# A change to a kernel

A Trainium2 kernel in raw Bass. Each change is traced through the code before it is run; then its result is given, and at the end why.

## The inputs

From the reference program:

~~~python
D_MODEL = 1024
BATCH = 1
SEQ = 512
DEPTH = 1
N_META = 16
EPS = 1e-6
ATT_HEADS = 8
ATT_HEAD_DIM = 64
ATT_WIDTH = ATT_HEADS * ATT_HEAD_DIM
Q_BLOCK = 128
HGRN_HEADS = 8
HGRN_K = 128
HGRN_V = 128
HGRN_KEY_WIDTH = HGRN_HEADS * HGRN_K
HGRN_WIDTH = HGRN_HEADS * HGRN_V
HGRN_CHUNK = 64
N_GROUPS = 4
EXPERTS_PER_GROUP = 8
N_EXPERTS = N_GROUPS * EXPERTS_PER_GROUP
TOP_K = 2
EXPERT_FF = 512
MOE_BLOCK = 128
IN_SIZES = (ATT_WIDTH, ATT_WIDTH, ATT_WIDTH, ATT_HEADS, HGRN_KEY_WIDTH, HGRN_KEY_WIDTH, HGRN_WIDTH, HGRN_WIDTH, D_MODEL, D_MODEL)
IN_WIDTH = sum(IN_SIZES)
D_FF = 2816
FOURIER_GROUPS = 8
FOURIER_GROUP_DIM = 64
D_FOURIER = FOURIER_GROUPS * FOURIER_GROUP_DIM
D_SCONV = 512
SCONV_WIDTH = 3
DN_HEADS = 4
DN_HEAD_DIM = 128
D_DN = DN_HEADS * DN_HEAD_DIM
DN_CONV_WIDTH = 3
CHUNK = 64
N_BRANCH = 3
PROJ_SIZES = (D_FOURIER, 3 * D_SCONV, 3 * D_DN, D_DN, 2 * DN_HEADS, 2 * DN_HEADS, N_BRANCH * D_MODEL)
_drawn_inputs = setup_inputs
def setup_inputs(seed=0):
    out = dict(first_inputs(seed))
    for name, value in second_inputs(seed + 1).items():
        if name != "x":
            out[name + "_2"] = value
    return out
def setup_inputs(seed=0):
    import zlib
    import numpy as np
    out = dict(_drawn_inputs(seed))
    spreads = {}
    factors = {'hgrn_norm_w': 3.416, 'b_router_group': 6.093, 'b_router_expert': 4.662, 'dn_norm_2': 3.91}
    for name, (base, spread) in spreads.items():
        noise = np.random.default_rng([zlib.crc32(name.encode()), seed]).standard_normal(out[name].shape)
        drawn = base * np.exp(spread * noise) if base else spread * noise
        out[name] = jnp.asarray(drawn.astype(out[name].dtype))
    for name, factor in factors.items():
        out[name] = (out[name] * factor).astype(out[name].dtype)
    return out
~~~

## The kernel

This version passes the check below. Parts that the changes do not touch are left out, as marked.

~~~python
from contextlib import ExitStack
import numpy as np
import concourse.bass as bass
from concourse import mybir
F32 = mybir.dt.float32
F32R = mybir.dt.float32r
I32 = mybir.dt.int32
U32 = mybir.dt.uint32
ALU = mybir.AluOpType
ACT = mybir.ActivationFunctionType
AX = mybir.AxisListType.X
MUL, ADD, SUB, MAX = ALU.mult, ALU.add, ALU.subtract, ALU.max
D, NM, S, L = 1024, 16, 512, 528
# ... lines 14 to 34 left out
    at, n = {}, 0
    for name, w in widths.items():
        at[name] = n
# ... lines 38 to 75 left out
    for n, (r0, r1) in enumerate(FOLD):
# ... lines 77 to 85 left out
        self.sem, self.base, self.n, self.engine = sem, base, 0, engine
    def next(self):
        self.n += 1
        return self.sem
# ... lines 90 to 92 left out
    def at(self, n):
        return self.sem, self.base + n
    def last(self):
        return self.sem, self.base + self.n
class Signals:
# ... lines 98 to 121 left out
    def close(self, kept=()):
# ... lines 123 to 125 left out
        self.open = list(kept)
class K:
    def __init__(self, nc, a, out):
        self.nc, self.a, self.out = nc, a, out
        self.P, self.V, self.A, self.G, self.SP = nc.tensor, nc.vector, nc.scalar, nc.gpsimd, nc.sync
        self.sig = Signals(nc)
        self.ps = nc.alloc_psum_tensor("ps", [128, 8, 512], F32).ap()
# ... lines 133 to 147 left out
        self.sq, self.rb = sb("sq", [128, 2, L]), sb("rb", [128, L])
        self.fin, self.eps2 = sb("fing", [128, 2, 8]), sb("eps2", [128, 1])
        self.ones, self.eps, self.warm = sb("o1", [128, 128]), sb("eps", [128, 1]), sb("warm", [128, 1])
# ... lines 151 to 153 left out
    def both(self, name, shape, st=None):
        at = -(-self.nc.sbuf_base // 32) * 32
        x = st.enter_context(self.nc.sbuf_tensor(name, shape, F32)).ap() if st else self.sb(name, shape)
        return x, self.nc.alloc_sbuf_tensor_at(name + "r", shape, F32R, offset=at).ap()
    def at(self, name, shape, offset, dt=F32):
        return self.nc.alloc_sbuf_tensor_at(name, shape, dt, offset=offset).ap()
    def high(self, st, name):
        self.uh = st.enter_context(self.nc.sbuf_tensor(name, [128, 8, L], F32R)).ap()
    def mm(self, out, lhsT, rhs, start, stop):
        return self.P.matmul(out, lhsT, rhs, start=start, stop=stop, skip_group_check=True)
# ... lines 164 to 177 left out
    def give(self, banks, *values):
        for b in banks:
            self.until[b] = values
    def busy(self, b, n):
        self.take(b)
        for _ in range(n):
            self.mm(self.ps[:, b, 0:128], self.ones, self.ones, True, True)
# ... lines 185 to 253 left out
def split(r0, r1):
    return [(r0, r1)] if r1 - r0 <= 512 else [(0, HF), (HF, L)]
# ... lines 256 to 259 left out
def linear(k, b, w, x, r0, r1, first=None):
    for t in range(len(w)):
        if first:
            k.P.wait_ge(*first.at(t + 1))
        for j, (c0, c1) in enumerate(split(r0, r1)):
            ins = k.mm(k.ps[:w[t].shape[-1], b + j, 0:c1 - c0], w[t], x[:, t, c0:c1], t == 0, t == len(w) - 1)
    return ins
def linear3(k, b, w, xh, xl, r0, r1, first=None, at=0):
    wh, wl = w
    n = len(wh)
    for t in range(n):
        if first:
            k.P.wait_ge(*first.at(at + t + 1))
        for p, (w, x) in enumerate(((wh, xh), (wh, xl), (wl, xh))):
            for j, (c0, c1) in enumerate(split(r0, r1)):
                ins = k.mm(k.ps[:, b + j, 0:c1 - c0], w[t], x[t][:, c0:c1],
                           t == 0 and p == 0, t == n - 1 and p == 2)
    return ins
def beside3(k, parts, banks, ws, xh, xl, r0, r1, t):
    ins = []
    k.P.wait_ge(*parts.high.at(t + 1))
    for b, (wh, wl) in zip(banks, ws):
        for p, w in enumerate((wh, wl)):
            for j, (c0, c1) in enumerate(split(r0, r1)):
                k.mm(k.ps[:, b + j, 0:c1 - c0], w[t], xh[t][:, c0:c1], t == 0 and p == 0, False)
    k.P.wait_ge(*parts.low.at(t + 1))
    for b, (wh, wl) in zip(banks, ws):
        for j, (c0, c1) in enumerate(split(r0, r1)):
            i = k.mm(k.ps[:, b + j, 0:c1 - c0], wh[t], xl[t][:, c0:c1], False, t == 7)
        ins.append(i)
    return ins
def first3(k, W, parts, banks, ws, xh, xl, r0, r1):
    cols = list(enumerate(split(r0, r1)))
    k.P.wait_ge(*parts.high.at(1))
    for i, b in enumerate(banks):
        k.P.wait_ge(*W.cast.at(i + 1))
        for j, (c0, c1) in cols:
            k.mm(k.ps[:, b + j, 0:c1 - c0], ws[i][0][0], xh[0][:, c0:c1], True, False)
    k.P.wait_ge(*parts.low.at(1))
    for i, b in enumerate(banks):
        for j, (c0, c1) in cols:
            k.mm(k.ps[:, b + j, 0:c1 - c0], ws[i][0][0], xl[0][:, c0:c1], False, False)
    for i, b in enumerate(banks):
        k.P.wait_ge(*W.rest.at(i + 1))
        for j, (c0, c1) in cols:
            k.mm(k.ps[:, b + j, 0:c1 - c0], ws[i][1][0], xh[0][:, c0:c1], False, False)
def tiles(ap, n):
    return [ap[:, t, :] for t in range(n)]
class Norm:
    def __init__(self, k, r0, gathered=False):
        self.k, self.r0, self.n = k, r0, L - r0
        self.gathered = k.sig.dve("gathered") if gathered else None
        sig = k.sig
        self.square, self.sumsq, self.log, self.root = sig.act("square"), sig.pe("sumsq"), sig.act("log"), sig.act("root")
        self.scaled = sig.dve("scaled")
        self.sigs = [self.square, self.sumsq, self.log, self.root, self.scaled] + ([self.gathered] if gathered else [])
    def table_act(self):
        self.k.table(ACT.Ln)
    def square_act(self, x, m, *values):
        k = self.k
        if m == 0:
            self.table_act()
        after(k.A, *values)
        if m >= 2:
            k.A.wait_ge(*(self.gathered.at(max(m - 2, 1)) if self.gathered else self.sumsq.at(m - 1)))
        k.A.activation(k.sq[:, m % 2, self.r0:L], x[:, m, self.r0:L], ACT.Square).then_inc(self.square.next(), 1)
    def sum_pe(self, m):
# ... lines 327 to 329 left out
        k.P.wait_ge(*self.square.at(m + 1))
        for j, (c0, c1) in enumerate(split(self.r0, L)):
            ins = k.mm(k.ps[:, 6 + j, 0:c1 - c0], k.ones, k.sq[:, m % 2, c0:c1], m == 0, m == 7)
# ... lines 333 to 335 left out
    def gather_dve(self, m):
        k, c = self.k, slice(self.r0, L)
        acc = k.rb[:, 0:self.n]
        k.V.wait_ge(*self.square.at(m + 1))
        if m > 1:
# ... lines 341 to 352 stand in the diff
            k.busy(2 * (k.turn % 3), behind)
    def root_act(self, *values, sums=None):
        k, n = self.k, self.n
        src = k.wide(6) if n > 512 else k.ps[:, 6, 0:n]
        rb = k.rb[:, 0:n]
        k.table(ACT.Ln)
        after(k.A, *values)
        k.A.wait_ge(*(sums or self.sumsq.at(1 if self.gathered else 8)))
# ... lines 361 to 363 left out
        k.A.activation(rb, rb, ACT.Exp, scale=-0.5).then_inc(self.root.next(), 1)
# ... lines 365 to 369 left out
        k.V.scalar_tensor_tensor(out=out[:, m, self.r0:L], in0=x[:, m, self.r0:L], scalar=w[m],
                                 in1=k.rb[:, 0:self.n], op0=MUL, op1=MUL).then_inc(self.scaled.next(), 1)
    def high_act(self, parts, m):
        k, r0 = self.k, self.r0
        parts.high_act(k.uT[:, m, r0:L], k.uh[:, m, r0:L], self.scaled.at(m + 1))
    def low_dve(self, parts, m, *values):
        k, r0 = self.k, self.r0
        parts.low_dve(k.uT[:, m, r0:L], k.uh[:, m, r0:L], k.ul[:, m, r0:L], m, *values)
class Entry:
    def __init__(self, k, r0, gains, y, hi, lo, ahead):
        self.k, self.r0, self.n, self.gains, self.W = k, r0, L - r0, gains, ahead
        self.y, self.hi, self.lo = y, hi, lo
        sig = k.sig
        self.parts = Parts(k, "e")
        self.square, self.log, self.root = sig.act("square"), sig.act("log"), sig.act("root")
        self.gathered, self.sumsq = sig.dve("gathered"), sig.pe("sumsq")
        self.sigs = [self.parts.high, self.parts.low, self.square, self.gathered, self.sumsq, self.log, self.root]
    def high_act(self, m, added):
        k, c = self.k, slice(self.r0, L)
        k.A.wait_ge(*added.at(m + 1))
        k.A.activation(self.hi[:, m, c], k.hT[:, m, c], ACT.Copy, scale=self.gains[m]).then_inc(self.parts.high.next(), 1)
    def low_dve(self, m):
        k, c = self.k, slice(self.r0, L)
        k.V.wait_ge(*self.parts.high.at(m + 1))
        k.V.scalar_tensor_tensor(out=self.lo[:, m, c], in0=k.hT[:, m, c], scalar=self.gains[m],
                                 in1=self.hi[:, m, c].bitcast(F32), op0=MUL, op1=SUB).then_inc(self.parts.low.next(), 1)
    def square_act(self, m):
        k, c = self.k, slice(self.r0, L)
        k.A.activation(self.y[:, m, c], k.hT[:, m, c], ACT.Square).then_inc(self.square.next(), 1)
    def gather_dve(self, m):
        k, y, c = self.k, self.y, slice(self.r0, L)
        k.V.wait_ge(*self.square.at(m + 1))
        if m > 1:
            k.V.wait_ge(*self.gathered.at(m - 1))
        k.V.tensor_tensor(y[:, 0, c], y[:, 0, c], y[:, m, c], ADD).then_inc(self.gathered.next(), 1)
    def between_pe(self, t):
        pass
    def sum_pe(self):
# ... lines 408 to 410 left out
        k.P.wait_ge(*self.gathered.at(7))
        for j, (c0, c1) in enumerate(split(self.r0, L)):
            ins = k.mm(k.ps[:, b + j, 0:c1 - c0], k.ones, self.y[:, 0, c0:c1], True, True)
# ... lines 414 to 417 left out
        rb = k.rb[:, 0:n]
# ... lines 419 to 423 left out
        k.A.activation(rb, rb, ACT.Exp, scale=-0.5).then_inc(self.root.next(), 1)
class Split:
    def __init__(self, k, name):
        self.k, self.place, self.size, self.before = k, [], [], {}
        self.cast, self.rest, self.used = k.sig.act("cast" + name), k.sig.dve("rest" + name), k.sig.pe("used" + name)
# ... lines 429 to 440 left out
    def cast_act(self, i):
        if i < len(self.place):
            self.k.A.wait_ge(*self.k.there(self.place[i]))
            self.k.A.copy(self.halves(i)[0], self.part(i)).then_inc(self.cast.next(), 1)
    def rest_dve(self, i):
        if i < len(self.place):
            self.k.V.wait_ge(*self.cast.at(i + 1))
            high, low = self.halves(i)
            self.k.V.tensor_tensor(low, self.part(i), high.bitcast(F32), SUB).then_inc(self.rest.next(), 1)
    def ahead_act(self, i, d=2):
        j = self.cast.n
        while j <= min(i + d, len(self.place) - 1) and self.place[j] - len(self.k.order) < self.place[i]:
            self.cast_act(j)
            j += 1
        self.before[i] = j
    def ahead_dve(self, i):
        for j in range(self.rest.n, self.before[i]):
            self.rest_dve(j)
# ... lines 459 to 471 left out
        V, h = self.k.V, h.bitcast(F32)
# ... lines 473 to 476 left out
def setup(k):
# ... lines 478 to 488 left out
    k.V.memset(k.ones, 1.0).then_inc(k.set.next(), 1)
    k.V.memset(k.eps, EPS).then_inc(k.set.next(), 1)
    k.join(k.set, k.ld_vec)
class FirstNorm:
    def __init__(self, k):
        self.k, self.n = k, Norm(k, 0)
        self.parts = Parts(k, "u1")
    def act(self, W):
        k = self.k
        for m in range(8):
            self.n.square_act(k.hT, m, k.ld_h[m // 2].last())
        W.cast_act(0)
        W.cast_act(1)
        self.n.root_act()
        for m in range(8):
            self.n.high_act(self.parts, m)
    def pe(self):
        for m in range(8):
            self.n.sum_pe(m)
        self.k.busy(0, 12)
    def dve(self, read, W):
        k = self.k
        W.rest_dve(0)
        W.rest_dve(1)
        for m in range(10):
            if m < 8:
                self.n.scale_dve(k.hT, [k.vec["mix"][:, i:i + 1] for i in range(8)], k.uT, m, k.ld_h[m // 2].last())
            if m >= 2:
                self.n.low_dve(self.parts, m - 2, read.at(m - 1))
class Attention:
    TODO = [(p, j, q) for p in range(4) for j in range(2) for q in range(4)]
    def __init__(self, k, st, norm, parts, oaT):
        self.ahead = None
        self.k, self.norm, self.parts, self.oaT = k, norm, parts, oaT
# ... lines 523 to 526 left out
        self.prob, self.probT = sb("P", [128, 3, L]), sb("PT", [128, 3, 5, 128])
# ... lines 528 to 533 left out
        self.gate_dve, self.ones_set, self.k_out = sig.dve("gate"), sig.dve("ones"), sig.dve("k")
        self.top, self.recip, self.prob_out, self.turn_dve = (sig.dve(n) for n in ("top", "recip", "prob", "turn"))
        self.vd, self.vd_out, self.vturn = k.sq[:, 1, :], sig.act("vd"), sig.pe("vturn")
        self.c_row = [sig.pdma("c0"), sig.pdma("c1")]
        self.sigs = [self.value, self.o_out, self.turn_dve]
        self.W = Split(k, "a")
        k.lend(*k.both("amore", [128, 3, SLOT], st))
        self.bank = {}
# ... lines 542 to 547 left out
    def pe(self):
        k, P = self.k, self.k.P
        P.wait_ge(*k.ld_wf.last())
        self.bank["forget"] = b = k.pair()
        for t in range(8):
            P.wait_ge(*self.norm.scaled.at(t + 1))
            for j, (c0, c1) in enumerate(split(0, L)):
                ins = k.mm(k.ps[0:8, b + j, 0:HF], k.wf[:, t, :], k.uT[:, t, c0:c1], t == 0, t == 7)
# ... lines 556 to 567 left out
    def project_pe(self, p):
        k, W = self.k, self.W
# ... lines 570 to 572 left out
        linear3(k, b, w, uh, ul, NM, L, None if p else self.parts.low).then_inc(W.used.next(), 1)
# ... lines 574 to 583 left out
        P = k.P
# ... lines 585 to 592 left out
        k, P = self.k, self.k.P
# ... lines 594 to 607 left out
        k, P = self.k, self.k.P
# ... lines 609 to 616 left out
        k, P = self.k, self.k.P
# ... lines 618 to 631 left out
        k, A = self.k, self.k.A
# ... lines 633 to 638 left out
        A.activation(f1, f1, ACT.Exp, scale=-1.0).then_inc(g.next(), 1)
        A.wait_ge(*g.last())
        A.activation(f1, f1, ACT.Ln, bias=1.0).then_inc(g.next(), 1)
# ... lines 642 to 665 left out
        k, A, i = self.k, self.k.A, p % 2
        W = self.W
# ... lines 668 to 682 left out
        k, V = self.k, self.k.V
# ... lines 684 to 723 left out
        k, V, i = self.k, self.k.V, p % 2
# ... lines 725 to 744 left out
        self.part, self.chunk, self.bank = {}, {}, {}
    def load(self, W, m):
        k = self.k
        self.W = W
# ... lines 749 to 752 left out
        k, P = self.k, self.k.P
# ... lines 754 to 773 left out
        k, A, i = self.k, self.k.A, self.part[m]
# ... lines 775 to 784 left out
        k, V = self.k, self.k.V
# ... lines 786 to 792 left out
        V.scalar_tensor_tensor(out=k.hT[:, m, NM:L], in0=self.gt[:, m % 2, :], scalar=1.0,
                               in1=k.ps[:, self.bank["prod", m], :], op0=ADD, op1=MUL).then_inc(self.mixed.next(), 1)
# ... lines 795 to 806 left out
class Hgrn:
# ... lines 808 to 832 left out
        self.W, self.part = W, part
        self.bank = {}
# ... lines 835 to 869 left out
        k, W = self.k, self.W
        wh, wl = W.halves_pe(self.part[n, h])
        self.bank[n, h] = b = self.pair()
# ... lines 873 to 899 left out
        k, P, i = self.k, self.k.P, h % 2
# ... lines 901 to 924 left out
    def output_pe(self, h, beat):
        k, P, i, i3 = self.k, self.k.P, h % 2, h % 3
# ... lines 927 to 946 left out
        if beat == 6:
            self.bank["sum", h] = b = self.row()
            P.wait_ge(*self.o_sq.at(h + 1))
            k.mm(k.ps[:, b, :], k.ones, k.sq[:, 0, 0:S], True, True).then_inc(self.sum.next(), 1)
            k.give((b,), self.o_log.at(h + 1))
    def act(self):
        A, lbv = self.k.A, self.lbv
# ... lines 954 to 985 left out
        k, A, i, i3 = self.k, self.k.A, h % 2, h % 3
# ... lines 987 to 1009 left out
        k, A, i3, b = self.k, self.k.A, h % 3, self.bank["vturn", h]
# ... lines 1011 to 1014 left out
        A, i = self.k.A, h % 2
# ... lines 1016 to 1028 left out
        k, A, i = self.k, self.k.A, h % 2
# ... lines 1030 to 1032 left out
    def output_act(self, h, n):
        k, A, i = self.k, self.k.A, h % 2
        if n == 5:
            A.wait_ge(*self.o_out.at(h + 1))
            A.activation(k.sq[:, 0, 0:S], self.oo[:, i, :], ACT.Square).then_inc(self.o_sq.next(), 1)
    def root_act(self, h):
        k, A = self.k, self.k.A
# ... lines 1040 to 1043 left out
        rb = k.rb[:, 0:S]
# ... lines 1045 to 1047 left out
        A.activation(rb, rb, ACT.Exp, scale=-0.5).then_inc(self.root.next(), 1)
    def dve(self):
        k, V = self.k, self.k.V
# ... lines 1051 to 1080 left out
        k, V, W, i = self.k, self.k.V, self.W, h % 2
# ... lines 1082 to 1107 left out
        k, V, i = self.k, self.k.V, h % 2
# ... lines 1109 to 1159 left out
        k, V, i, i3 = self.k, self.k.V, h % 2, h % 3
# ... lines 1161 to 1181 left out
class MixOut:
    def __init__(self, k, st, oh, oh_at, gt, nrm, W):
        self.k, self.oh, self.oh_at, self.gt, self.nrm, self.W = k, oh, oh_at, gt, nrm, W
# ... lines 1185 to 1193 left out
        self.bank = {}
# ... lines 1195 to 1197 left out
        self.bank[i] = b = k.pair()
        linear3(k, b, w, tiles(xh, 8), tiles(xl, 8), r0, r0 + S, first).then_inc(self.W.used.next(), 1)
        k.give((b, b + 1), free)
    def pe(self):
# ... lines 1202 to 1215 left out
        k.P.wait_ge(*self.nrm.gathered.at(7))
# ... lines 1217 to 1231 left out
        k, A, W = self.k, self.k.A, self.W
# ... lines 1233 to 1257 left out
        k, V, W = self.k, self.k.V, self.W
# ... lines 1259 to 1353 left out
class Route:
    def __init__(self, k, st, mix, nxt):
        self.k, self.mix, self.norm, self.nxt = k, mix, mix.nrm, nxt
# ... lines 1357 to 1379 left out
        self.biased, self.gdiff, self.vdiff, self.both = (sig.dve(n) for n in ("biased", "gdiff", "vdiff", "both"))
# ... lines 1381 to 1386 left out
        self.bank = {}
    def pe(self):
        k, P = self.k, self.k.P
# ... lines 1390 to 1407 left out
        ins = k.mm(k.ps[:, b + 1, 0:32], k.ones, self.pre[:, 3, :], True, True)
# ... lines 1409 to 1434 left out
        A, ps, b = self.k.A, self.k.ps, self.bank["row", i]
# ... lines 1436 to 1439 left out
    def act(self):
        k, A = self.k, self.k.A
        norm, mix = self.norm, self.mix
        A.wait_ge(*mix.logits.at(8))
        A.wait_ge(*norm.gathered.at(6))
# ... lines 1445 to 1450 left out
        A.activation(self.rt, self.rt, ACT.Exp, scale=-0.5).then_inc(self.rooted.next(), 1)
# ... lines 1452 to 1471 left out
    def first_dve(self, out, eq, w):
        V, s, m = self.k.V, self.step, self.s[:, 3, 0:4]
# ... lines 1474 to 1478 left out
        V.tensor_tensor(out, eq, m.unsqueeze(2).to_broadcast(list(eq.shape)), ALU.is_equal).then_inc(s.next(), 1)
    def dve(self):
        k, V, mix, iota = self.k, self.k.V, self.mix, self.k.con["io"]
# ... lines 1482 to 1489 left out
        k, V, s = self.k, self.k.V, self.step
# ... lines 1491 to 1525 left out
        V.scalar_tensor_tensor(out=ee, in0=oh[:, 0], scalar=-BIG, in1=ee, op0=MUL, op1=ADD).then_inc(s.next(), 1)
# ... lines 1527 to 1549 left out
        k, V, s = self.k, self.k.V, self.step
# ... lines 1551 to 1555 left out
    def place_dve(self):
        k, V, s = self.k, self.k.V, self.step
# ... lines 1558 to 1576 left out
        V.tensor_tensor_scan(end, k.ones[:, 0:32], nob, 0.0, MUL, ADD).then_inc(s.next(), 1)
# ... lines 1578 to 1585 left out
        V.scalar_tensor_tensor(out=f(6), in0=f(9), scalar=-64.0, in1=f(6), op0=MUL, op1=ADD).then_inc(s.next(), 1)
# ... lines 1587 to 1593 left out
        V.scalar_tensor_tensor(out=f(11), in0=f(11), scalar=NE - 1.0, in1=f(7), op0=ADD, op1=SUB).then_inc(s.next(), 1)
        V.wait_ge(*s.last())
        V.scalar_tensor_tensor(out=f(10), in0=f(9), scalar=1.0, in1=f(11), op0=ALU.min, op1=MUL).then_inc(s.next(), 1)
# ... lines 1597 to 1624 left out
class Experts:
    def __init__(self, k, st, route, more, free, nxt, ahead):
        self.nxt, self.ahead = nxt, ahead
# ... lines 1628 to 1630 left out
        both = k.both("rmore", [128, more, SLOT], st)
        used = k.at("rused", [128, 1, SLOT], 100032), k.at("rusedr", [128, 1, SLOT], 100032, F32R)
# ... lines 1633 to 1646 left out
        self.x_out, self.silu, self.y_act, self.high = sig.act("exout"), sig.act("silu"), sig.act("ey"), sig.act("eyhigh")
        self.prod, self.h_out, self.y_dve, self.low = sig.dve("eprod"), sig.dve("ehout"), sig.dve("ey"), sig.dve("eylow")
        self.ones, self.added, self.split = sig.dve("eones"), sig.dve("eadded"), sig.dve("esplit")
# ... lines 1650 to 1698 left out
    def to_pe(self, n):
        k, b, (q, m) = self.k, self.bank("to", n), divmod(n, 8)
        k.take(b)
        if m == 0:
            k.P.wait_ge(*self.low.at(q + 2 if q == NE // 2 - 1 else q + 1))
            k.P.wait_ge(*self.ones.at(q + 1))
# ... lines 1705 to 1740 left out
    def act(self):
        k, A = self.k, self.k.A
        self.rows_act(0)
        for e in range(NE + 1):
# ... lines 1745 to 1757 left out
            if e:
# ... lines 1759 to 1764 left out
                if e > NE - 2:
                    A.wait_ge(*self.y_act.at(e))
                    A.copy(self.yh[q % 2][p:p + 64, 0:512], self.yb[q % 2][p:p + 64, 0:512]).then_inc(self.high.next(), 1)
                elif p:
                    A.wait_ge(*self.y_dve.at(e))
                    A.wait_ge(*self.y_act.at(e))
# ... lines 1771 to 1774 left out
        k, A = self.k, self.k.A
# ... lines 1776 to 1814 left out
    def first_rest_dve(self):
        k, V = self.k, self.k.V
        y, yh, yl = (x[1][0:64] for x in (self.yb, self.yh, self.yl))
        V.wait_ge(*self.y_dve.at(NE - 1))
        V.tensor_copy(yh[:, 512:1024], y[:, 512:1024]).then_inc(self.split.next(), 1)
        V.wait_ge(*self.split.last())
        V.wait_ge(*self.high.at(NE // 2))
        V.tensor_tensor(yl, y, yh.bitcast(F32), SUB).then_inc(self.low.next(), 1)
    def second_rest_dve(self):
# ... lines 1824 to 1827 left out
        V.tensor_copy(yh[:, 512:1024], out).then_inc(self.split.next(), 1)
        V.wait_ge(*self.split.last())
        V.tensor_tensor(yl[:, 512:1024], out, yh[:, 512:1024].bitcast(F32), SUB).then_inc(self.y_dve.next(), 1)
# ... lines 1831 to 1960 left out
class BlockEnd:
    def __init__(self, k):
# ... lines 1963 to 1973 left out
        self.sigs = [self.small, self.gathered, self.scale_h, self.mhigh, self.mlow, self.msum, self.mlog, self.mroot,
                     self.square, self.sumsq, self.log, self.root, self.mean, self.rlog, self.rroot, self.rsum,
                     self.parts.high, self.parts.low, k.ld_m2]
# ... lines 1977 to 1983 left out
    def meta_dve(self):
        k, V, x = self.k, self.k.V, self.k.hT[:, :, 0:NM]
        y = k.sq[:, 0, 0:8 * NM].rearrange("p (a c) -> p a c", a=8)
        V.wait_ge(*k.ld_m2.at(16))
        V.tensor_tensor(y, x, x, MUL).then_inc(self.small.next(), 1)
    def meta_pe(self):
# ... lines 1990 to 1992 left out
        for m in range(8):
            ins = k.mm(k.ps[:, 7, 0:NM], k.ones, k.sq[:, 0, NM * m:NM * m + NM], m == 0, m == 7)
# ... lines 1995 to 2003 left out
    def act(self, added, W):
# ... lines 2005 to 2007 left out
        for m in range(8):
            A.wait_ge(*added.at(4 * NE - 7 + m))
            A.activation(k.uh[:, m, NM:L], k.hT[:, m, NM:L], ACT.Copy, scale=k.fin[:, 1, m:m + 1]).then_inc(
                self.parts.high.next(), 1)
            if m == 3:
                k.table(ACT.Ln)
                W.cast_act(3)
            if m >= 3:
                self.square_act(m - 3)
        for m in range(5, 8):
            self.square_act(m)
    def square_act(self, m):
        k = self.k
        k.A.activation(self.squares[:, m, :], k.hT[:, m, NM:L], ACT.Square).then_inc(self.square.next(), 1)
    def dve(self, exp, W):
# ... lines 2023 to 2031 left out
        for i in range(3):
            W.rest_dve(i)
        add(2)
        for m in range(1, 8):
# ... lines 2036 to 2038 left out
            if m >= 3:
                self.gather_dve(m - 3)
            if m == 5:
                W.rest_dve(3)
        for m in range(5, 8):
            self.gather_dve(m)
    def gather_dve(self, m):
        k, V = self.k, self.k.V
        sq, w = self.squares[:, m, :], k.fin[:, 0, m:m + 1]
        V.wait_ge(*self.square.at(m + 1))
        if m:
            V.wait_ge(*self.gathered.at(m))
            V.scalar_tensor_tensor(out=self.acc, in0=sq, scalar=w, in1=self.acc, op0=MUL, op1=ADD).then_inc(
                self.gathered.next(), 1)
        else:
            V.tensor_scalar(self.acc, sq, w, None, MUL).then_inc(self.gathered.next(), 1)
    def low_dve(self, m):
        k = self.k
        k.V.wait_ge(*self.parts.high.at(m + 1))
        k.V.scalar_tensor_tensor(out=self.lo[:, m, NM:L], in0=k.hT[:, m, NM:L], scalar=k.fin[:, 1, m:m + 1],
                                 in1=k.uh[:, m, NM:L].bitcast(F32), op0=MUL, op1=SUB).then_inc(self.parts.low.next(), 1)
    def pe(self, exp):
        self.exp = exp
        self.k.busy(0, 8)
# ... lines 2063 to 2069 left out
    def sum_pe(self):
        k = self.k
        k.take(6)
        k.P.wait_ge(*self.gathered.at(8))
        k.mm(k.ps[:, 6, :], k.ones, self.acc, True, True).then_inc(self.sumsq.next(), 1)
# ... lines 2075 to 2087 left out
    def mean_pe(self):
# ... lines 2089 to 2091 left out
        k.mm(k.ps[:, b, :], k.ones, self.squares[:, 0, :], True, True).then_inc(self.mean.next(), 1)
        k.give((b, b + 1), self.rlog.at(1))
    def late_act(self):
        k, r = self.k, self.k.sq[:, 0, 0:S]
# ... lines 2096 to 2100 left out
    def late_dve(self, m):
        k, h = self.k, self.k.hT[:, m, NM:L]
        k.V.wait_ge(*self.rroot.at(1))
        k.V.scalar_tensor_tensor(out=h, in0=h, scalar=k.vec["fin"][:, m:m + 1], in1=k.sq[:, 0, 0:S], op0=MUL,
# ... lines 2105 to 2140 left out
class Ffn:
    NT = [8, 8, 6]
    def __init__(self, k, st, name, r0, norm, W, w_fi, w_fo, g1, nxt, free):
# ... lines 2144 to 2152 left out
        self.post = Norm(k, r0, True)
# ... lines 2154 to 2158 left out
        self.sigs = [self.added] if nxt is None else [self.added, nxt.parts.low, nxt.gathered, nxt.square]
# ... lines 2160 to 2183 left out
    def give(self, b, value):
        self.k.give((b, b + 1) if self.r0 == 0 else (b,), value)
    def first_pe(self):
# ... lines 2187 to 2192 left out
        for t in range(8):
            norm.between_pe(t)
            if t == 0:
                ws = [self.W.columns(i) for i in range(3)]
                first3(k, self.W, norm.parts, banks, ws, uh, ul, self.r0, L)
            else:
                ins = beside3(k, norm.parts, banks, ws, uh, ul, self.r0, L, t)
# ... lines 2200 to 2223 left out
    def pe(self):
# ... lines 2225 to 2228 left out
        for g in range(3):
# ... lines 2230 to 2244 left out
            for m in range(4 if g == 2 and not self.nxt else 8):
# ... lines 2246 to 2248 left out
                hs = [(8 * g + x) % 10 for x in range(nt)]
                linear3(k, b, w, [self.hh[:, x, :] for x in hs], [self.hl[:, x, :] for x in hs],
                        r0, L, None if m else self.ph.low, 8 * g).then_inc(self.W.used.next(), 1)
                k.give((b, b + 1), self.y.at(8 * g + m + 1))
# ... lines 2253 to 2259 stand in the diff
        k, r0, W, nxt = self.k, self.r0, self.W, self.nxt
        for i in range(4, 7):
            W.cast_act(i)
        self.norm.root_act()
        for g in range(3):
# ... lines 2265 to 2272 left out
            for m in range(8):
                W.ahead_act(self.out(g, m))
                if g == 0 and m == 4 and r0 == 0:
                    self.norm.late_act()
                if g == 2 and m and (nxt or m <= 4):
# ... lines 2278 to 2289 stand in the diff
                nxt.high_act(m, self.added)
                nxt.square_act(m)
                if m == 5:
                    nxt.W.cast_act(3)
    def dve(self):
        k, r0, V, W, y, nxt = self.k, self.r0, self.k.V, self.W, self.k.uT, self.nxt
        rb = self.row(k.rb[:, 0:L - r0])
        for g in range(3):
# ... lines 2298 to 2311 left out
                V.tensor_tensor(self.row(s), self.row(s), rb, MUL).then_inc(self.prod.next(), 1)
                self.ph.low_dve(s, self.hh[:, n % 10, r0:L], self.hl[:, n % 10, r0:L], n)
                if g == 1 and r0 == 0:
                    self.norm.late_dve(j)
            for m in range(8):
# ... lines 2317 to 2323 stand in the diff
                dst, src = self.row(y[:, m, r0:L]), self.acc(self.bank[i])
                if g == 0:
                    V.tensor_copy(dst, src).then_inc(self.y.next(), 1)
                else:
                    V.wait_ge(*self.y.at(8 * g - 7 + m))
                    V.tensor_tensor(dst, src, dst, ADD).then_inc(self.y.next(), 1)
                    if g == 2 and m >= 2:
                        self.post.gather_dve(m - 1)
# ... lines 2332 to 2341 stand in the diff
            if nxt and m:
                nxt.low_dve(m - 1)
        if nxt:
            nxt.low_dve(7)
            nxt.W.rest_dve(3)
            for m in range(1, 8):
                nxt.gather_dve(m)
    def add_dve(self, m):
        k, V, r0 = self.k, self.k.V, self.r0
        h = k.hT[:, m, r0:L]
        V.wait_ge(*self.post.scaled.at(m + 1))
        V.scalar_tensor_tensor(out=h, in0=k.uT[:, m, r0:L], scalar=0.5, in1=h, op0=MUL, op1=ADD).then_inc(
            self.added.next(), 1)
class Tail:
    POOLED = ((0, 1, 2, 3, 4, 5, 6), (4, 5, 6, 7))
    SENT = (((0, 2), (2, 4), (4, 6), (6, 8)), ((4, 6), (6, 8), (0, 2), (2, 4)))
    def __init__(self, f, st):
        self.f, self.k, self.post = f, f.k, f.post
        k, sig = f.k, f.k.sig
        self.first, self.root = sig.pe("tfirst"), sig.act("troot")
        self.square, self.gathered, self.sumsq, self.log = sig.act("tsquare"), sig.dve("tgathered"), sig.pe("tsumsq"), \
# ... lines 2363 to 2373 left out
    def y_at(self, x, m):
        return self.f.y.at(17 + m + 4 * x if m >= 4 else 17 + m)
# ... lines 2376 to 2381 left out
    def product_pe(self, x, m):
# ... lines 2383 to 2392 left out
        k.give((b,), self.y_at(x, m))
    def pe(self):
# ... lines 2395 to 2402 left out
        k.P.wait_ge(*self.gathered.at(4))
        k.mm(k.ps[:, 6, 0:256], k.ones, acc[:, self.half(0)], True, True).then_inc(self.sumsq.next(), 1)
# ... lines 2405 to 2407 left out
        k.P.wait_ge(*self.gathered.at(7))
        k.mm(k.ps[:, 7, 0:256], k.ones, acc[:, self.half(1)], True, False)
        k.P.wait_ge(*self.square.at(8))
        k.mm(k.ps[:, 7, 0:256], k.ones, k.sq[:, 1, self.cols(1)], False, True).then_inc(self.sumsq.next(), 1)
    def square_act(self, x, m):
        k, c = self.k, self.cols(x)
        k.A.wait_ge(*self.y_at(x, m))
        k.A.wait_ge(*(self.gathered.at(4 * x + m - 5) if m >= 6 else self.post.gathered.at(m - 2)))
        k.A.activation(k.sq[:, m % 2, c], k.uT[:, m, c], ACT.Square).then_inc(self.square.next(), 1)
# ... lines 2417 to 2422 left out
    def act(self):
        self.k.table(ACT.Ln)
        for x in range(2):
            for m in range(4, 8):
                self.square_act(x, m)
            self.root_act(x)
    def y_dve(self, x, m):
# ... lines 2430 to 2433 left out
    def gather_dve(self, x, m):
        k, V, acc = self.k, self.k.V, self.k.rb[:, self.half(x)]
        V.wait_ge(*self.square.at(4 * x + m - 3))
        V.wait_ge(*(self.gathered.at(4 * x + m - 4) if m > 4 else self.post.gathered.at(3)))
        V.tensor_tensor(acc, k.sq[:, m % 2, self.cols(x)], acc, ADD).then_inc(self.gathered.next(), 1)
    def scale_dve(self, x, m):
        k, V, y = self.k, self.k.V, self.k.uT[:, m, self.cols(x)]
        V.wait_ge(*self.root.at(x + 1))
        V.wait_ge(*self.y_at(x, m))
# ... lines 2443 to 2449 left out
    def dve(self):
        k, V = self.k, self.k.V
        self.post.gather_dve(3)
        V.tensor_scalar(self.gain, gain_all(k, self.f.g1), 0.5, None, MUL).then_inc(self.halved.next(), 1)
        for m in range(4, 8):
            self.y_dve(0, m)
            if m > 4:
                self.gather_dve(0, m - 1)
        self.gather_dve(0, 7)
        self.y_dve(1, 4)
        self.y_dve(1, 5)
        self.gather_dve(1, 4)
        self.scale_dve(0, 0)
        self.scale_dve(0, 1)
        self.y_dve(1, 6)
        self.gather_dve(1, 5)
        self.scale_dve(0, 2)
        self.scale_dve(0, 3)
        self.y_dve(1, 7)
        self.gather_dve(1, 6)
# ... lines 2470 to 2516 left out
class Decays:
    def __init__(self, k, st):
        self.k = k
        sb = lambda name, shape: st.enter_context(k.nc.sbuf_tensor(name, shape, F32)).ap()
        self.bl = k.sq[0:16, 1, :]
# ... lines 2522 to 2578 left out
    def pe2(self):
# ... lines 2580 to 2586 left out
        k.mm(k.ps[0:C2, b, 96:144], k.ones[0:C2, 0:C2], g, True, True).then_inc(self.cums.next(), 1)
# ... lines 2588 to 2928 left out
class DeltaNet:
# ... lines 2930 to 3004 left out
    def at(self, x, d, n):
        return x[:, d, C2 * n:C2 * n + C2]
# ... lines 3007 to 3062 left out
    def norm_pe(self, h, x):
        k = self.k
        self.bank["norm", h, x] = b = self.beside()
        k.P.wait_ge(*self.square.at(2 * h + x + 1))
# ... lines 3067 to 3071 left out
    def prepare_pe(self, h, fill):
        k, P = self.k, self.k.P
        for y, n in enumerate("vk"):
            x = self.source(n, h)
            P.wait_ge(*(self.unit.at(2 * h + 1) if y else self.silu.at(3 * h + 3)))
            for g in range(2):
                self.bank["turn", h, y, g] = b = self.one()
                for c in range(3):
                    c0 = C2 * (3 * g + c)
# ... lines 3081 to 3198 left out
    def finish_pe(self, h, fill):
# ... lines 3200 to 3203 left out
        k.mm(k.ps[:, b, :], k.ones, k.sq[:, 0, 0:S], True, True).then_inc(self.osum.next(), 1)
# ... lines 3205 to 3253 left out
    def square_act(self, n, h, x):
        self.k.A.wait_ge(*self.silu.last())
        self.k.A.activation(self.xb[:, x, 1:L + 1], self.source(n, h), ACT.Square).then_inc(self.square.next(), 1)
# ... lines 3257 to 3363 left out
    def finish_act(self, h, fill):
        k, A = self.k, self.k.A
        A.wait_ge(*self.of_add.at(6 * h + 6))
        A.activation(k.sq[:, 0, 0:S], self.of[:, NM:L], ACT.Square).then_inc(self.osq.next(), 1)
# ... lines 3368 to 3375 left out
    def dve(self):
# ... lines 3377 to 3381 left out
        for h in range(4):
# ... lines 3383 to 3387 left out
            for d in range(2):
                V.tensor_tensor(self.k.sq[:, d, :], self.source("q", h), self.EG[:, d, :], MUL).then_inc(
# ... lines 3390 to 3394 left out
            if h == 3:
                self.heads.W.rest_dve(0)
                self.heads.W.rest_dve(1)
# ... lines 3398 to 3589 left out
class MixerEnd:
    def __init__(self, k, st, heads, gates, net, gains, nxt):
# ... lines 3592 to 3594 left out
        self.g_back, self.h_back = sig.pdma("gback"), sig.pdma("hback")
        self.gated, self.merged = sig.dve("dgated"), sig.dve("merged")
        self.y_act, self.y_dve, self.scaled, self.added = sig.act("my"), sig.dve("my"), sig.dve("mscaled"), sig.dve("madd")
        self.W = Split(k, "m2")
        self.pm, self.post = Parts(k, "mg"), Norm(k, NM, True)
# ... lines 3600 to 3606 stand in the diff
            for x in range(2):
                self.W.load(k.a["w_o2"][c, :, 1024 * x:1024 * x + 1024])
    def first_pool(self, net):
        G = self.k.G
# ... lines 3611 to 3616 left out
    def pe(self):
# ... lines 3618 to 3633 left out
            k.give((b,), self.gated.at(m + 1))
        k.turn = 2
        for m in range(8):
            w = self.W.halves_pe(m)
# ... lines 3638 to 3645 stand in the diff
            self.pm.high_act(k.hT[:, m, NM:L], k.uh[:, m, NM:L], self.merged.at(m + 1), scale=0.5)
            if m in (2, 4):
# ... lines 3648 to 3662 stand in the diff
            self.nxt.square_act(m)
            if m == 5:
                self.nxt.W.cast_act(3)
    def dve(self):
        k, V, W, y = self.k, self.k.V, self.W, self.gb
        for m in range(10):
# ... lines 3669 to 3677 left out
            if m in (1, 3):
                self.heads.W.rest_dve(m // 2 + 2)
            if m == 6:
                W.rest_dve(0)
            if m >= 2:
                n = m - 2
                self.pm.low_dve(k.hT[:, n, NM:L], k.uh[:, n, NM:L], k.ul[:, n, NM:L], n, scale=0.5)
        W.rest_dve(1)
        for m in range(8):
# ... lines 3687 to 3701 stand in the diff
            if m:
                self.nxt.low_dve(m - 1)
        self.nxt.low_dve(7)
        self.nxt.W.rest_dve(3)
        for m in range(1, 8):
            self.nxt.gather_dve(m)
    def add_dve(self, m):
        k, V = self.k, self.k.V
        V.wait_ge(*self.post.scaled.at(m + 1))
# ... lines 3711 to 3763 left out
def side(*parts):
    a = np.concatenate(parts, axis=2)
# ... lines 3766 to 3862 left out
~~~

## The check

Each version is built for the chip and then run in the instruction-level simulator with its race detector on. The run must end, and the outputs must be finite and agree with the reference within bounds. A version can fail by a data race, a semaphore race, a deadlock, NaN or inf, wrong values, a read of memory that it has not written, or a refusal by the build. The simulator fills memory that was never written with NaN and refuses most reads of bytes that still belong to an earlier tile.

## Change 1, to the kernel above

~~~diff
--- before.py
+++ after.py
@@ -341,12 +341,15 @@
             k.V.wait_ge(*self.gathered.at(m - 1))
         k.V.tensor_tensor(acc, k.sq[:, m % 2, c], k.sq[:, 0, c] if m == 1 else acc, ADD).then_inc(self.gathered.next(), 1)
     def gathered_pe(self, before=0, behind=0):
-        k = self.k
+        k, parts = self.k, list(enumerate(split(0, self.n)))
         k.take(6, 7)
-        k.busy(6, before)
-        k.P.wait_ge(*self.gathered.at(7))
-        for j, (c0, c1) in enumerate(split(0, self.n)):
-            ins = k.mm(k.ps[:, 6 + j, 0:c1 - c0], k.ones, k.rb[:, c0:c1], True, True)
+        k.P.wait_ge(*self.gathered.at(6))
+        for j, (c0, c1) in parts:
+            k.mm(k.ps[:, 6 + j, 0:c1 - c0], k.ones, k.rb[:, c0:c1], True, False)
+        k.busy(0, before)
+        k.P.wait_ge(*self.square.at(8))
+        for j, (c0, c1) in parts:
+            ins = k.mm(k.ps[:, 6 + j, 0:c1 - c0], k.ones, k.sq[:, 1, self.r0 + c0:self.r0 + c1], False, True)
         ins.then_inc(self.sumsq.next(), 1)
         k.give((6, 7), self.log.at(1))
         if behind:
@@ -2253,7 +2256,7 @@
                 if g == 0 and m == 2 and r0 == 0:
                     self.norm.mean_pe()
         if self.nxt:
-            self.post.gathered_pe(8, 14)
+            self.post.gathered_pe(0, 20)
         else:
             self.tail.pe()
     def act(self):
@@ -2278,12 +2281,12 @@
                     self.post.square_act(k.uT, m - 1, self.y.at(16 + m))
                     if nxt and m >= 6:
                         nxt.W.cast_act(m - 6)
+                    if nxt and m == 7:
+                        nxt.W.cast_act(2)
         if nxt is None:
             self.tail.act()
             return
         self.post.square_act(k.uT, 7, self.y.at(24))
-        if nxt:
-            nxt.W.cast_act(2)
         self.post.root_act()
         if nxt:
             for m in range(8):
@@ -2317,7 +2320,8 @@
                 i = self.out(g, m)
                 W.ahead_dve(i)
                 if nxt and g == 2 and m == 7:
-                    nxt.W.rest_dve(0)
+                    for x in range(3):
+                        nxt.W.rest_dve(x)
                 if not nxt and g == 2 and m >= 4:
                     continue
                 V.wait_ge(*W.used.at(i + 1))
@@ -2332,10 +2336,6 @@
         if nxt is None:
             self.tail.dve()
             return
-        self.post.gather_dve(7)
-        if nxt:
-            nxt.W.rest_dve(1)
-            nxt.W.rest_dve(2)
         for m in range(8):
             self.post.scale_dve(y, self.gain1, y, m, self.y.at(17 + m))
             self.add_dve(m)
@@ -3600,7 +3600,7 @@
         self.sigs = [self.added, nxt.parts.low, nxt.gathered, nxt.square]
         self.bank = {}
     def y_at(self, m):
-        return (self.y_act if m % 2 else self.y_dve).at(m // 2 + 1)
+        return self.y_dve.at(5) if m == 7 else (self.y_act if m % 2 else self.y_dve).at(m // 2 + 1)
     def sp(self):
         k = self.k
         for c in range(4):
@@ -3638,8 +3638,8 @@
             self.bank["o", m] = b = k.pair()
             linear3(k, b, w, tiles(k.uh, 8), tiles(k.ul, 8), NM, L,
                     None if m else self.pm.low).then_inc(self.W.used.next(), 1)
-            k.give((b, b + 1), self.y_at(m))
-        self.post.gathered_pe(13, 14)
+            k.give((b, b + 1), self.y_at(m), *([self.post.square.at(8)] if m == 7 else []))
+        self.post.gathered_pe(0, 22)
     def act(self):
         k, A, W, y = self.k, self.k.A, self.W, self.gb
         for m in range(8):
@@ -3648,15 +3648,17 @@
                 W.cast_act(m // 2 - 1)
         for m in range(8):
             W.ahead_act(m)
-            if m % 2:
+            if m % 2 and m < 7:
                 A.wait_ge(*W.used.at(m + 1))
                 A.copy(y[:, m, NM:L], k.ps[:, self.bank["o", m], :]).then_inc(self.y_act.next(), 1)
             if m:
                 self.post.square_act(y, m - 1, self.y_at(m - 1))
             if m >= 6:
                 self.nxt.W.cast_act(m - 6)
-        self.post.square_act(y, 7, self.y_at(7))
         self.nxt.W.cast_act(2)
+        A.wait_ge(*W.used.at(8))
+        A.wait_ge(*self.post.gathered.at(5))
+        A.activation(k.sq[:, 1, NM:L], k.ps[:, self.bank["o", 7], :], ACT.Square).then_inc(self.post.square.next(), 1)
         self.post.root_act()
         for m in range(8):
             self.nxt.high_act(m, self.added)
@@ -3687,15 +3689,15 @@
             W.ahead_dve(m)
             if m == 7:
                 self.nxt.W.rest_dve(0)
-            if m % 2 == 0:
+                self.post.gather_dve(5)
+                self.post.gather_dve(6)
+                self.nxt.W.rest_dve(1)
+                self.nxt.W.rest_dve(2)
+            if m % 2 == 0 or m == 7:
                 V.wait_ge(*W.used.at(m + 1))
                 V.tensor_copy(y[:, m, NM:L], k.ps[:, self.bank["o", m], :]).then_inc(self.y_dve.next(), 1)
-            if m >= 3:
+            if 3 <= m < 7:
                 self.post.gather_dve(m - 2)
-        self.post.gather_dve(6)
-        self.post.gather_dve(7)
-        self.nxt.W.rest_dve(1)
-        self.nxt.W.rest_dve(2)
         for m in range(8):
             self.post.scale_dve(y, self.gains, y, m, self.y_at(m))
             self.add_dve(m)
~~~

### Trace

1. The hunks in order.
- `Norm.gathered_pe`: the sum on banks 6 and 7 becomes two accumulating matmuls per part, over `k.rb` after `gathered.at(6)` and over `k.sq[:, 1, ...]` after `square.at(8)`. The filler moves to bank 0.
- `Ffn.pe`: arguments become (0, 20).
- `Ffn.act`: `nxt.W.cast_act(2)` moves ahead of the last square.
- `Ffn.dve`: three `rest_dve` calls now come before the last accumulate, and `gather_dve(7)` is removed.
- `MixerEnd.y_at`: m == 7 maps to `y_dve.at(5)`.
- `MixerEnd.pe`: the last pair's `give` gains `post.square.at(8)`, and the arguments become (0, 22).
- `MixerEnd.act`: the m = 7 copy is removed, and the last Square reads PSUM directly.
- `MixerEnd.dve`: gathers 5 and 6 and the rests come inside m = 7, the copy of m = 7 moves here, and gather 7 is removed.

2. Is the new sum complete? `gather_dve(1)` writes `sq[:, 1] + sq[:, 0]` into `acc`. Each later m adds one square, and the count after `gather_dve(m)` is m. So `gathered.at(6)` means squares 0 to 6 are in `k.rb`. Square 7 lies in `sq[:, 7 % 2] = sq[:, 1]`, and `square.at(8)` covers it. The eight squares are each summed once.

3. Are slices and accumulation right? `square_act` writes `sq[:, 1, r0:L]`, while `rb` is indexed from 0, so `self.r0 + c0:self.r0 + c1` matches. For r0 = 16, n = 512 there is one part, in bank 6. For r0 = 0, n = 528 there are two parts, in banks 6 and 7. The first matmul carries start True, the second start False, over identical columns, and the PSUM page of the Trainium skill says such a second matmul adds where the bit is set. With `before` 0 no filler is written between them. Only the second increments `sumsq`. Matmuls complete in program order, so that increment covers both reads.

4. Can `rb` or `sq[:, 1]` be overwritten under the PE? The root writes `rb` only after `sumsq.at(1)`. No gather 7 remains to write it. Later DVE scaling uses the root's result. Before square 7, `sq[:, 1]` held square 5, and gather 5 is its reader. In `Ffn`, `square_act` with m = 7 waits `gathered.at(max(5, 1))`. In `MixerEnd` the written wait is `self.post.gathered.at(5)`. Both close.

5. Does `Ffn` deadlock, as DVE now waits for three casts before y 24? At ACT m = 6, g = 2, square 5 waits `y.at(22)` and `gathered.at(3)`, then cast 0 follows. At m = 7, square 6 waits `y.at(23)` and `gathered.at(4)`, then casts 1 and 2 follow. DVE has y 23 and gather 5 done at its m = 6, so the casts do not wait on the blocked DVE.

The weight slots for those casts may depend on earlier `W.used` values. The PE's product m = 7 needs its own halves, which `ahead_act` and `ahead_dve` produce first, and a pair of banks freed by earlier outputs. It needs none of the three rests. The loading code is left out, but no printed wait closes a cycle.

6. `busy(0, 0)` still executes `self.take(b)`. In `Ffn` that can wait at most for outputs up to `y.at(24)`. DVE produces that before gather 6, which the PE has already awaited. No cycle follows. In `MixerEnd`, with `k.turn = 2` and three rotating pairs, the last output may lie in banks 0 and 1; `take` then waits for `y_dve.at(5)` and `square.at(8)`. Neither producer waits on the sum.

7. `MixerEnd` counts: DVE copies m = 0, 2, 4, 6, 7, so 7 is the fifth, as `y_dve.at(5)` says. ACT copies 1, 3, 5, and `y_act.at(3)` is the last needed. The squares are seven from `square_act` and one direct, making eight. Gathers 1 to 4 run at m = 3 to 6, then 5 and 6 at m = 7. Gather 6 waits square 7, which ACT issues after `y_dve.at(4)`, done at DVE's m = 6. Rests 0 to 2 wait casts 1 to 3, all issued before ACT's new wait on `W.used.at(8)`. No cycle.

8. The new PSUM operand: ACT reads `k.ps[:, self.bank["o", 7], :]`, 512 fp32 values, and writes 512 in `sq[:, 1, NM:L]`. Both are legal. The PE's writes to that bank end before `W.used.at(8)`.

9. But DVE also reads that bank. Its lines are `V.wait_ge(*W.used.at(m + 1))`, then `V.tensor_copy(y[:, m, NM:L], k.ps[:, self.bank["o", m], :])` with m = 7. ACT's are `A.wait_ge(*W.used.at(8))`, `A.wait_ge(*self.post.gathered.at(5))`, then the activation. Is one reader ordered behind the other? ACT waits for gather 5, which on DVE precedes gather 6, rest 1, rest 2 and the copy. It does not wait for `y_dve.at(5)`. DVE does not wait for `square.at(8)` before the copy.

In the likely timing, DVE finishes gather 6 and the rests while the PE runs product 7. Both engines are then released by the same increment of `W.used`, and they read 512 columns of one bank on all four quadrants together.

10. Does a pair of reads count? There is no byte hazard, as neither writes the bank. The Trainium skill's PSUM page, however, counts ScalarE reads against VectorE reads on one bank and quadrant as a collision, with an error and mostly wrong data. Before the change the last output had a single PSUM reader: ACT copied it, and the square read `y` from SBUF. The extra `self.post.square.at(8)` in `give` only orders the PE's reuse of the bank behind both readers.

11. Remaining: `scale_dve` for m = 7 waits `y_at(7)`, now DVE's own copy, so the bytes are written. ACT squares of m < 7 read `y` before the root, and the scaling comes after it. The following `busy(2 * (k.turn % 3), behind)` takes its bank first.

12. Sums, counts, slot reuse and waits all close. The one open place is the unordered pair in step 9, a PSUM bank conflict between ACT and DVE at `bank["o", 7]`. Whether the detector reports two reads is not shown by any printed line, so a pass stays well possible. The forecast is a bank conflict, met at the last output of `MixerEnd`.

Verdict before the run: it fails with a data race (chance of passing: 45 in 100).

### Result

The version failed with a data race.

~~~text
PsumBankConflict: PSUM bank conflict (core 0): Activation READ(ps) and the earlier DVE READ(ps) both use PSUM bank 0, partitions 0-31, and nothing orders them: the earlier instruction is DVE instruction #2052 and engine Activation is only synchronized with DVE instructions through #2048.
Prior Instruction I-22307 : DVE TensorCopy wait:S[pe_vturn35]>=29 out=[dt.float32@mgb_21685_set+3712:[[4224, 128], [1, 512]]] in=[dt.float32@ps_set:[[4096, 128], [1, 512]]]  update:S[dve_prob32]++1
Current Instruction I-22175 : ACT Activation wait:S[dve_gate27]>=94 out=[dt.float32@sq_set+544:[[1056, 128], [1, 512]]] in=[dt.float32@ps_set:[[4096, 128], [1, 512]], 0, 1, 0] func=ActivationFunctionType.Square  update:S[act_row59]++1
~~~

## Trying a fix

Step 9 found it. In bank 0, DVE TensorCopy #2052 is the m = 7 copy; ACT's Square is synchronized only through #2048, `gather_dve(5)`. The two reads need an order. A DVE wait on `post.square.at(8)` keeps ACT's direct PSUM read first.

~~~diff
--- before.py
+++ after.py
@@ -3694,4 +3694,6 @@
                 self.nxt.W.rest_dve(1)
                 self.nxt.W.rest_dve(2)
+            if m == 7:
+                V.wait_ge(*self.post.square.at(8))
             if m % 2 == 0 or m == 7:
                 V.wait_ge(*W.used.at(m + 1))
~~~

The copy now follows the completed Square. ACT needs `W.used.at(8)` and gather 5, both reached before the new DVE wait, and cast 2 is issued earlier. PE may wait for `y_dve.at(5)` in `busy(0, 0)`, but neither reader needs that sum. No count or space changes. What remains is a fault behind this one, perhaps in left-out slot code, so a pass is likely. Chance of passing: 88 in 100.

The patched version passed the check.

The pass confirms that the added wait orders the two reads in the simulator; the patched version was not run on a chip. It cures the fault and gives up only their overlap. `post.square.at(8)` in `give` is now implied by `y_dve.at(5)`. The forecast's "both reached before the new DVE wait" is true of gather 5 only: DVE can reach that wait while the PE still runs product 7.

## Why change 1 failed

The rule comes from the message and from the Trainium skill's PSUM page: two engines on one bank and quadrant collide, reads against reads included. By that page, such reads that overlap in time on a chip raise error 1004 and mostly return wrong data; this kernel was not run on one. Before the change, ACT alone read the last output in this bank, and its Square read the copy in SBUF.

The trace in hindsight. Steps 9 and 10 decided it. Step 7's "square 7" is the seventh square, of m = 6, while steps 2 and 4 use that name for the square of m = 7. Recounted: `y_dve.at(5)` is the fifth DVE copy (0, 2, 4, 6, 7), the eighth square is the direct one, and six gathers are in `rb`.

Step 12 left open whether the detector reports two reads; the message settles that it does. Step 6's possibility that the last output lies in banks 0 and 1 is settled for bank 0. Step 5 rested partly on the left-out weight-loading code. The patched version keeps the split sum and the early rests, so the doubts about deadlock there are settled for the simulator.

To carry over. When a change lets a second engine read or write a PSUM bank in a 32-partition quadrant that another engine also accesses, look for a wait that orders one access after the other, even if both are reads. A shared wait on the matmul, or a hold on the bank's reuse, does not separate two readers.
